# A change to a kernel

A Trainium2 kernel in raw Bass. Each change is traced through the code before it is run; then its result is given, and at the end why.

## The inputs

From the reference program:

~~~python
D_MODEL = 1024
BATCH = 1
SEQ = 512
DEPTH = 2
HEAD_DIM = 64
GRID_W = 64
MEM_LEN = 256
Q_BLOCK = 128
ROPE_THETA = 10000.0
EPS = 1e-6
NEG = -1e30
A_HEADS = 8
A_KV_HEADS = 2
B_HEADS = 8
B_KV_HEADS = 2
B_WINDOW = 128
C_HEADS = 8
C_Q_RANK = 256
C_KV_RANK = 128
C_NOPE = 64
C_ROPE = 32
C_V = 64
D_HEADS = 8
D_WIN_R = 8
D_WIN_C = 16
X_HEADS = 4
X_HEAD_DIM = 128
D_FF = -(-8 * D_MODEL // (3 * 256)) * 256
AB_SIZES = (A_HEADS * HEAD_DIM, A_KV_HEADS * HEAD_DIM, A_KV_HEADS * HEAD_DIM,
            B_HEADS * HEAD_DIM, B_KV_HEADS * HEAD_DIM, B_KV_HEADS * HEAD_DIM)
CD_SIZES = (C_Q_RANK, C_KV_RANK, C_ROPE,
            D_HEADS * HEAD_DIM, D_HEADS * HEAD_DIM, D_HEADS * HEAD_DIM)
IN_AB = sum(AB_SIZES)
IN_CD = sum(CD_SIZES)
MIX_AB = (A_HEADS + B_HEADS) * HEAD_DIM
MIX_CD = C_HEADS * C_V + D_HEADS * HEAD_DIM
DEPTH_2 = 1
N_BRANCH = 3
MIX_W = D_MODEL // 2
RWKV_HEAD = 64
RWKV_HEADS = MIX_W // RWKV_HEAD
RWKV_DECAY_RANK = 64
RWKV_A_RANK = 64
RWKV_G_RANK = 128
def setup_inputs(seed=0):
    out = dict(first_inputs(seed))
    for name, value in second_inputs(seed + 1).items():
        if name != "x":
            out[name + "_2"] = value
    return out
def setup_inputs(seed=0):
    import zlib
    import numpy as np
    out = dict(_drawn_inputs(seed))
    spreads = {}
    factors = {'g_mix': 2.736,
     'g_qa': 8.0,
     'g_ka': 8.0,
     'sink_b': 8.0,
     'g_cq': 8.0,
     'g_ckv': 5.859,
     'rpb_d': 4.681,
     'g_xq': 4.938,
     'g_mem': 3.441,
     'norm_mix_2': 3.113,
     'rw_w_up_2': 3.531,
     'rw_a0_2': 5.598,
     'rw_k_k_2': 64.0,
     'rw_k_a_2': 8.0,
     'rw_ln_w_2': 42.718,
     'rw_ln_b_2': 45.898,
     's5_a_re_2': 64.0,
     's5_a_im_2': 38.792,
     's5_b_re_2': 55.264,
     's5_b_im_2': 55.472,
     's5_c_re_2': 55.024,
     's5_c_im_2': 55.2,
     's5_log_step_2': 40.088,
     's5_b_glu_2': 64.0,
     'gla_norm_2': 7.718,
     'norm_mem_2': 8.0,
     'norm_xattn_2': 8.0,
     'norm_ffn_2': 17.846,
     'ffn_conv_b_2': 18.183,
     'norm_final_2': 7.995}
    for name, (base, spread) in spreads.items():
        noise = np.random.default_rng([zlib.crc32(name.encode()), seed]).standard_normal(out[name].shape)
        drawn = base * np.exp(spread * noise) if base else spread * noise
        out[name] = __import__('jax').numpy.asarray(drawn.astype(out[name].dtype))
    for name, factor in factors.items():
        out[name] = (out[name] * factor).astype(out[name].dtype)
    return out
~~~

## The kernel

This version passes the check below. Parts that the changes do not touch are left out, as marked.

~~~python
from contextlib import ExitStack
from dataclasses import dataclass
from typing import Any, Callable
import numpy as np
import concourse.bass as bass
from concourse import mybir
ALU = mybir.AluOpType
ACT = mybir.ActivationFunctionType
AX = mybir.AxisListType
F32 = mybir.dt.float32
P = 128
S = 512
D = 1024
DT = D // P
# ... lines 15 to 19 left out
CH = 64
# ... lines 21 to 25 left out
RING = 5
# ... lines 27 to 41 left out
MIX_ORDER = (0, 1, 2, 3, 4, 5, 6, 7, 8, 9, 12, 13, 10, 11)
# ... lines 43 to 92 left out
    pairs = head_pairs(64, 4)
# ... lines 94 to 129 left out
    up = np.concatenate([a['gla_gk_up_2'][0], np.zeros((16, 256), np.float32)])
    w.put(pack_columns(np.concatenate([up] * 4), seq(0, 256)))
    w.align(UNIT_BLOCKS)
    mixed = np.concatenate([seq(r0 + P * m, P) for m in MIX_ORDER])
# ... lines 134 to 167 left out
    at, out = 0, {}
# ... lines 169 to 208 left out
    at, out = 0, {}
# ... lines 210 to 243 left out
    rows = lambda f, fill, sign: np.concatenate([pad(64, fill), sign * f(lat).T, pad(16, fill), f(lat).T, pad(16, fill)])
# ... lines 245 to 250 left out
    def up(self, n=1):
        self.total += n
        return self.sem, n
    def at(self, n):
        return self.sem, self.base + n
    def now(self):
        return self.sem, self.total
SIGNALS = ['loaded', 'projected', 'freed', 'squared', 'summed', 'rooted', 'copied', 'normed', 'rotated',
           'scored', 'biased', 'maxed', 'exped', 'scaled', 'turned', 'turncopied', 'weighted', 'headout', 'biasin0', 'biasin1', 'biasin2', 'biasin3',
           'vec', 'act', 'pool', 'used', 'gated', 'merged', 'mixed',
           'output', 'prepared', 'resid_squared', 'accumulated',
# ... lines 262 to 264 left out
           'r_cum', 'r_dif', 'r_exp', 'r_g', 'r_kk', 'r_ln', 'r_low', 'r_masked', 'r_ms',
           'r_mv', 'r_mvp', 'r_r', 'r_rank', 'r_ranked', 'r_root', 'r_scored', 'r_sq', 'r_sum',
           'r_t', 'r_tok', 'r_tt', 'r_turned', 'r_u', 'r_u0', 'r_u0p', 'r_vb', 'r_w',
           'r_wp',
           'w_sum', 'w_p', 'w_p1', 'w_u', 'w_c', 'w_c11', 't_sum', 'd_x', 'd_freed', 's5_bt', 'conv_gate', 'conv_up',
# ... lines 270 to 276 stand in the diff
          'm_acc': 'r_O', 'm_read': 'r_T', 'y_sum': 'r_r', 'y_ms': 'r_rank', 'y_ln': 'r_ranked', 'y_root': 'r_root', 's5_u': 'r_scored', 'used_gain': 'r_sq', 'x_in0': 'r_sum', 'x_in1': 'r_t', 'x_in2': 'r_tok', 'x_in3': 'r_tt', 'x_in4': 'r_wp',
          'vec_in': 'r_turned', 'const_in': 'r_u', 'ropes_in': 'r_u0', 'opened': 'r_u0p', 'v_out': 'r_vb', 'c_v_out': 'r_w'}
def weave(*programs):
    due = [[next(p, None), n, p] for n, p in enumerate(programs)]
    due = [d for d in due if d[0] is not None]
    while due:
        first = min(due, key=lambda d: (d[0], d[1]))
        first[0] = next(first[2], None)
        if first[0] is None:
            due.remove(first)
class S5Tables:
# ... lines 288 to 290 left out
        self.net, self.s = net, net.s
# ... lines 292 to 299 left out
        for dst, src in ((self.small[:, :], self.net.s5_small_d), (self.big[:, :, :], self.net.s5_big_d)):
# ... lines 301 to 328 left out
        src = self.bb[:, j, :] if j < 2 else self.big[:, j - 2, :]
# ... lines 330 to 333 left out
        s, ps = self.s, self.net.ps
# ... lines 335 to 342 left out
    def dve(self, dve):
# ... lines 344 to 356 left out
        ts = lambda o, a, x, y, p, q: step(dve.tensor_scalar(o, a, x, y, p, q))
# ... lines 358 to 399 left out
            dve.tensor_tensor(part(self.bb[:, j, :]), part(self.bb[:, j, :]), tmp, op).then_inc(*s['mixed'].up())
            dve.wait_ge(*s['mixed'].at(j + 1))
            yield
        dve.tensor_scalar(self.big[:, 3, :], self.big[:, 3, :], -1.0, None, ALU.mult).then_inc(*s['mixed'].up())
# ... lines 404 to 406 left out
        dve.tensor_tensor(sq[:, 0, :], cos, cos, ALU.mult).then_inc(*s['vec'].up())
        dve.tensor_tensor(sq[:, 1, :], sin, sin, ALU.mult).then_inc(*s['vec'].up())
        dve.tensor_tensor(mag, mag, mag, ALU.mult).then_inc(*s['vec'].up())
        step(dve.tensor_tensor(sq[:, 2, :], cos, sin, ALU.mult))
        dve.tensor_tensor(pr, sq[:, 0, :], sq[:, 1, :], ALU.subtract).then_inc(*s['vec'].up())
# ... lines 412 to 417 left out
            dve.tensor_tensor(out, out, tmp, op).then_inc(*s['mixed'].up())
# ... lines 419 to 427 left out
                dve.tensor_scalar(self.ca[:, 1, :], self.ca[:, 0, :], -1.0, None, ALU.mult).then_inc(*s['vec'].up())
# ... lines 429 to 436 left out
            dve.tensor_tensor(new_re, re, c, ALU.mult).then_inc(*s['vec'].up())
            step(dve.tensor_tensor(x, im, d, ALU.mult))
            dve.tensor_tensor(new_re, new_re, x, ALU.subtract).then_inc(*s['vec'].up())
            if k == 6:
                yield
            dve.tensor_tensor(new_im, re, d, ALU.mult).then_inc(*s['vec'].up())
            step(dve.tensor_tensor(y, im, c, ALU.mult))
            step(dve.tensor_tensor(new_im, new_im, y, ALU.add))
            dve.tensor_tensor(sq[:, 0, :], pr, pr, ALU.mult).then_inc(*s['vec'].up())
            dve.tensor_tensor(sq[:, 1, :], pi, pi, ALU.mult).then_inc(*s['vec'].up())
            step(dve.tensor_tensor(sq[:, 2, :], pr, pi, ALU.mult))
            dve.tensor_tensor(pr, sq[:, 0, :], sq[:, 1, :], ALU.subtract).then_inc(*s['vec'].up())
# ... lines 449 to 467 left out
def pair_bank(i):
    return 4 - 4 * (i % 2)
# ... lines 470 to 472 left out
    def __init__(self, net, top, bottom, kb, gain=None, second=None, banks=None, heads=None, ready=None, ends=False):
        p, tag, half = net.place, net.names, top.shape[1]
        net.names += 1
        self.net, self.s, self.top, self.bottom, self.gain, self.second = net, net.s, top, bottom, gain, second
        self.banks, self.heads, self.ready = banks, heads, ready
# ... lines 478 to 480 left out
        self.ts, self.sums = p(f'hid_sums{tag}', [P, 3, half, 256], kb[0]), p(f'd_sums{tag}', [P, 2, 4, S], kb[1])
# ... lines 482 to 485 left out
        self.first = net.block_at // UNIT_BLOCKS
# ... lines 487 to 501 left out
        net, lo = self.net, slice(0, 256)
        if step == 1:
            net.await_units(pe, self.first, 0)
        top, _ = net.pair_units(self.first, 0)
# ... lines 506 to 514 left out
    def pe(self, pe, between=None, before_last=None):
        net, s, ts, sums, first, n_chunks = self.net, self.s, self.ts, self.sums, self.first, len(self.chunks)
# ... lines 517 to 568 left out
        net.block_at = (first + 2 * n_chunks * self.PAIRS) * UNIT_BLOCKS
        net.unit = first + 2 * n_chunks * self.PAIRS - 1
    LAST_AT = {1: (4, 0), 6: (4, 1), 7: (5, 0), 2: (6, 0), 4: (6, 1), 5: (1, 0), 3: (7, 0)}
    def last_region(self, name):
        bank, j = self.LAST_AT[name]
        return self.net.ps[:, bank, 256 * j:256 * j + 256]
    def last_pair_pe(self, pe, banks):
        net, s, ts, first, chunks = self.net, self.s, self.ts, self.first, self.chunks
        lo, hi, q, ones, ps = slice(0, 256), slice(256, 512), self.PAIRS - 1, net.c('ones'), net.ps
# ... lines 578 to 614 left out
        net, s, u, v, done, q = self.net, self.s, self.u, self.v, self.done, self.PAIRS - 1
        lo, hi, m, at = slice(0, 256), slice(256, 512), 2 * self.PAIRS - 2, self.last_region
        def add(t, part, y, signal='vec'):
# ... lines 618 to 624 left out
            dve.tensor_scalar(ms[:, part], net.ps[:, banks[n], part], 1.0 / D, EPS, ALU.mult, ALU.add).then_inc(*s['vec'].up())
# ... lines 626 to 629 left out
        dve.tensor_copy(u[:, :], at(1)).then_inc(*s['vec'].up())
        add(m, lo, at(1))
        dve.wait_ge(*s['vec'].now())
        dve.tensor_tensor(u[:, :], u[:, :], at(6), ALU.add).then_inc(*s['vec'].up())
# ... lines 634 to 636 left out
        dve.tensor_tensor(v[:, :], u[:, :], at(7), ALU.add).then_inc(*s['vec'].up())
# ... lines 638 to 665 left out
        net = self.net
# ... lines 667 to 669 left out
        net, s, m = self.net, self.s, DT - 2
# ... lines 671 to 691 left out
        net, s, n_chunks = self.net, self.s, len(self.chunks)
# ... lines 693 to 696 left out
        top, bottom = net.pair_units(self.first, g)
# ... lines 698 to 700 left out
        k, x, y, ts, lo, hi = self.chunks[c], self.top, self.bottom, self.ts, slice(0, 256), slice(256, 512)
        self.net.sum_rhs(dve, [x[:, k, lo], x[:, k, hi], y[:, k, lo], y[:, k, hi]],
                         [x[:, k, hi], ts[:, 0, k, :], ts[:, 1, k, :], ts[:, 2, k, :]], self.s['t_sum'])
    def dve(self, dve, between=None):
        net, s, n_chunks = self.net, self.s, len(self.chunks)
# ... lines 706 to 725 left out
            dve.tensor_copy(u[:, :], region(q, 0)).then_inc(*s['vec'].up())
# ... lines 727 to 730 left out
            dve.tensor_tensor(u[:, :], u[:, :], region(q, 1), ALU.add).then_inc(*s['vec'].up())
            dve.wait_ge(*s['w_p'].at(done(q, 2)))
            dve.wait_ge(*s['vec'].now())
            dve.tensor_tensor(v[:, :], u[:, :], region(q, 2), ALU.add).then_inc(*s['vec'].up())
# ... lines 735 to 760 left out
                    dve.tensor_scalar(net.root[:, :], net.sumsq[:, :], self.second(0), None, ALU.mult).then_inc(*s['vec'].up())
# ... lines 762 to 771 left out
    def act(self, act, between=None):
        net, s = self.net, self.s
# ... lines 774 to 786 left out
class MergeFill:
    BOTH, GATES = DT, DT // 2
    def __init__(self, net, ys, low, merged, sg, tmp, g, gate_rw, y_rw, sums):
        self.net, self.s, self.ps = net, net.s, net.ps
        self.ys, self.low, self.merged, self.sg, self.tmp, self.g = ys, low, merged, sg, tmp, g
        self.gate_rw, self.y_rw = gate_rw, y_rw
        self.s1, self.s2, self.s3 = (t[:, :] for t in sums)
        self.pairs, self.units = self.BOTH + self.GATES, []
# ... lines 795 to 807 left out
    def schedule(self, times, then, step, end):
# ... lines 809 to 814 left out
        for kind, i in self.items:
            if kind == 'pair':
                both = i < self.BOTH
                first, late = take(4), take(4 if both and i else 0)
# ... lines 819 to 825 left out
    def branch_pe(self, pe, b, due):
        s, net = self.s, self.net
        side = net.contract_steps(pe, self.ps[:, 6, :], net.tiles(self.ys[b // DT]), s['f_branch'])
        for k in range(4):
# ... lines 830 to 833 left out
            next(side)
        next(side, None)
    def pair_pe(self, pe, p, due):
        s, net = self.s, self.net
        steps, late, own = due
        both = p < self.BOTH
        yield steps[0]
        net.align(UNIT_BLOCKS)
# ... lines 842 to 848 stand in the diff
                yield from self.branch_pe(pe, 2 * p - 1, late)
# ... lines 850 to 855 left out
                    pe.wait_ge(*read)
# ... lines 857 to 862 stand in the diff
            yield from self.branch_pe(pe, 2 * p, own)
    def pe(self, pe):
        s, net = self.s, self.net
        for (kind, i), due in zip(self.items, self.due):
            if kind == 'pair':
# ... lines 868 to 879 left out
            else:
                if i == 0:
                    self.last_unit = net.block_at // UNIT_BLOCKS
                side = net.contract_steps(pe, self.ps[:, self.last_bank(i), :], net.tiles(self.y_rw), s['f_branch'])
                for k in range(4):
# ... lines 885 to 887 left out
                    if i == 1 and k == 0:
                        pe.wait_ge(*s['w_c11'].at(self.pairs))
                    if i == 2 and k == 0:
                        pe.wait_ge(*s['w_c'].at(2 * self.pairs))
# ... lines 892 to 897 left out
    def act(self, act):
        s = self.s
        for (kind, i), due in zip(self.items, self.due):
            if kind == 'pair':
# ... lines 902 to 908 left out
                act.activation(out[:, 0, 0:256], self.ps[:, 5, 0:256], ACT.Sigmoid).then_inc(*s['w_c11'].up())
# ... lines 910 to 912 left out
                act.activation(rest, rest, ACT.Sigmoid).then_inc(*s['f_sig'].up())
# ... lines 914 to 929 left out
    def pair_sums(self, dve, p, part):
        s, net = self.s, self.net
        u = self.units[p]
        top, bottom = net.ring[:, u % RING, :], net.ring[:, (u + 1) % RING, :]
        a11, a12, a21, a22 = top[:, 0:512], top[:, 512:1024], bottom[:, 0:512], bottom[:, 512:1024]
        if part == 0:
# ... lines 936 to 953 stand in the diff
        for part in range(2):
            self.pair_sums(dve, 0, part)
        for (kind, i), due in zip(self.items, self.due):
            if kind == 'pair':
                (steps, late, own), out = due, self.target(i)
# ... lines 959 to 964 left out
                    dve.wait_ge(*s['f_done'].at(2 * i - 1))
# ... lines 966 to 972 stand in the diff
                yield steps[7] + 0.9
                dve.wait_ge(*s['w_p'].at(7 * i + 4))
                dve.wait_ge(*s['w_u'].at(3 * i + 1))
                if late:
                    dve.wait_ge(*s['f_done'].at(2 * i))
# ... lines 978 to 983 stand in the diff
                    self.pair_sums(dve, i + 1, 0)
# ... lines 985 to 989 left out
                if follows:
                    self.pair_sums(dve, i + 1, 1)
# ... lines 992 to 1005 left out
class Evacuation:
    def __init__(self, net, early, late):
        self.net, self.s, self.base = net, net.s, net.s['v_out'].total
        self.early, self.late = ([(net.s['v_p'].at(n), *c) for n, *c in copies] for copies in (early, late))
    def act(self, act, copies):
        for wait, engine, dst, src in copies:
# ... lines 1012 to 1019 left out
    def done(self, late):
        return self.s['v_out'].sem, self.base + len(self.early) + (len(self.late) if late else 0)
# ... lines 1022 to 1055 left out
class Net:
# ... lines 1057 to 1112 left out
    def next_block(self, pe, n=1):
        u, j = divmod(self.block_at, UNIT_BLOCKS)
        if u != self.unit:
            pe.wait_ge(self.arrived[u % RING], 16 * (u // RING + 1))
            self.unit = u
        self.block_at += n
        return self.ring[:, u % RING, j * P:(j + n) * P]
    def release(self, mm):
# ... lines 1121 to 1128 stand in the diff
            mm = pe.matmul(out, w, r, start=(k == 0), stop=(k == len(rhs) - 1))
            if k == len(rhs) - 1:
                mm.then_inc(*signal.up())
            else:
                self.release(mm)
    def contract_steps(self, pe, out, rhs, signal, deferred=False):
        for k, r in enumerate(rhs):
            if deferred:
                pe.wait_ge(*self.s['prepared'].at(k + 1))
            w = self.next_block(pe)
            mm = pe.matmul(out, w, r, start=(k == 0), stop=(k == len(rhs) - 1))
            if k == len(rhs) - 1:
                mm.then_inc(*signal.up())
# ... lines 1142 to 1144 left out
    def group_steps(self, pe, bank, rhs, signal, deferred=False, ready='prepared'):
        for k, r in enumerate(rhs):
            if deferred:
                pe.wait_ge(*self.s[ready].at(k + 1))
# ... lines 1149 to 1152 left out
            if k == len(rhs) - 1:
                mm.then_inc(*signal.up())
# ... lines 1155 to 1158 left out
    def contract_tokens(self, pe, outs, lhs, n, signal, between=None):
        self.align(n)
        for k, tiles in enumerate(lhs):
# ... lines 1162 to 1164 left out
            for t, (out, l) in enumerate(zip(outs, tiles)):
                mm = pe.matmul(out, l, w, start=(k == 0), stop=(k == len(lhs) - 1))
                if k == len(lhs) - 1:
                    mm.then_inc(*signal.up())
# ... lines 1169 to 1592 left out
    def pair_units(self, first, i):
        u = first + 2 * i
        return self.ring[:, u % RING, :], self.ring[:, (u + 1) % RING, :]
    def await_units(self, engine, first, i):
        for u in (first + 2 * i, first + 2 * i + 1):
            engine.wait_ge(self.arrived[u % RING], 16 * (u // RING + 1))
    def sum_weights(self, dve, top, bottom, out, n, signal):
        s, w = self.s, n * P
        a11, a12, a21, a22 = top[:, 0:w], top[:, 4 * P:4 * P + w], bottom[:, 0:w], bottom[:, 4 * P:4 * P + w]
        s1, s2, s3, s4 = (out[:, j, 0:w] for j in range(4))
        dve.tensor_tensor(s1, a21, a22, ALU.add).then_inc(*s['vec'].up())
        first = s['vec'].now()
        dve.tensor_tensor(s3, a11, a21, ALU.subtract).then_inc(*s['vec'].up())
        dve.wait_ge(*first)
        dve.tensor_tensor(s2, s1, a11, ALU.subtract).then_inc(*s['vec'].up())
        dve.wait_ge(*s['vec'].now())
        dve.tensor_tensor(s4, a12, s2, ALU.subtract).then_inc(*signal.up())
    def sum_rhs(self, dve, b, t, signals):
        s = self.s
        b11, b12, b21, b22 = b
        t1, t2, t3, t4 = t
        for out, x, y in ((t1, b12, b11), (t2, b22, t1), (t4, b21, t2), (t3, t2, b11)):
# ... lines 1615 to 1621 stand in the diff
        bank = pair_bank(i) if bank is None else bank
        sw = sums[:, i % 2, :, :]
        lo, hi = slice(0, 256), slice(256, 512)
        a11, a12, a22 = (lambda k: half(top, k)), (lambda k: half(top, 4 + k)), (lambda k: half(bottom, 4 + k))
        sk = lambda j: (lambda k: half(sw[:, j, :], k))
        tk = lambda j: (lambda k: ts[:, j, k, :])
        self.await_units(pe, first, i + 1)
        if i >= 2:
            pe.wait_ge(*s['w_c11'].at(i - 1))
        p1, p6, p7, p5 = (0, a11, lambda k: h[:, k, lo], True), (1, sk(1), tk(1), True), (2, sk(2), tk(2), True), (3, sk(0), tk(0), True)
# ... lines 1632 to 1637 stand in the diff
                pe.wait_ge(*s['w_sum'].at(i + 1))
                if hold:
                    pe.wait_ge(*hold)
            if i == 0 and product in (p6, p7, p5, p4):
                pe.wait_ge(*s['t_sum'].at({p6: 2, p7: 3, p5: 1, p4: 4}[product]))
            if n == 2 and i >= 2:
                pe.wait_ge(*s['w_c'].at(2 * i - 2))
            if product is p2:
                if i:
                    pe.wait_ge(*s['w_u'].at(3 * i + 1))
                else:
                    pe.wait_ge(*s['w_p1'].at(1))
            if product in (p4, p3):
                pe.wait_ge(*s['w_u'].at(3 * i + (2 if product is p4 else 3)))
            for k in range(4):
                if i == 0 and product in (p1, p2):
                    pe.wait_ge(*s['prepared'].at(k + (1 if product is p1 else 5)))
                mm = pe.matmul(ps[:, bank + at, 0:256], w(k), x(k), start=start and k == 0, stop=k == 3, skip_group_check=not start)
                if k == 3:
                    mm.then_inc(*s['w_p'].up())
                elif n == 6 and k == 1:
                    self.unit_done(mm, first + 2 * i + 4)
        self.block_at = (first + 2 * i + 4) * UNIT_BLOCKS
        self.unit = first + 2 * i + 3
    def two_steps(self, pe, i, unit, sums, ts, banks, hold=0):
        s, ps, h = self.s, self.ps, self.h
        top, bottom = self.ring[:, unit % RING, :], self.ring[:, (unit + 1) % RING, :]
        half = lambda w, k: w[:, k * P:(k + 1) * P]
        lo, hi = slice(0, 256), slice(256, 512)
        a, b = banks
        sk = lambda j: (lambda k: half(sums[j], k))
        tk = lambda j: (lambda k: ts(j, k))
        p1, p6 = (a, lo, lambda k: half(top, k), lambda k: h[:, k, lo]), (a, hi, sk(1), tk(1))
        p7, p5 = (b, lo, sk(2), tk(2)), (b, hi, sk(0), tk(0))
        p2 = a, lo, lambda k: half(top, 4 + k), lambda k: h[:, 4 + k, lo]
        p4 = b, lo, lambda k: half(bottom, 4 + k), tk(3)
        p3 = b, hi, sk(3), lambda k: h[:, 4 + k, hi]
        for u in (unit, unit + 1):
            pe.wait_ge(self.arrived[u % RING], 16 * (u // RING + 1))
        for n, (bank, part, w, x) in enumerate((p1, p6, p7, p5, p2, p4, p3)):
            if n == 1:
                pe.wait_ge(*s['w_s2'].at(i + 1))
            if n == 4:
                pe.wait_ge(*s['w_u'].at(3 * i + 1))
            if n == 5:
                pe.wait_ge(*s['w_u'].at(3 * i + 3))
            if n == 6:
                pe.wait_ge(*s['w_s4'].at(i + 1))
            for k in range(4):
                mm = pe.matmul(ps[:, bank, part], w(k), x(k), start=n in (0, 2) and k == 0, stop=k == 3, skip_group_check=True)
                if k == 3:
                    mm.then_inc(*s['w_p'].up())
                elif n == hold and k == 0:
                    self.unit_done(mm, unit)
                elif n == 6 and k == 1:
                    self.unit_done(mm, unit + 2)
                if k == 3 and n == 6:
                    self.block_at, self.unit = (unit + 2) * UNIT_BLOCKS, unit + 1
                if k % 2:
                    yield
    def two_sums(self, dve, i, unit, sums, part):
        s = self.s
        top, bottom = self.ring[:, unit % RING, :], self.ring[:, (unit + 1) % RING, :]
        a11, a12, a21, a22 = top[:, 0:512], top[:, 512:1024], bottom[:, 0:512], bottom[:, 512:1024]
        s1, s2, s3, s4 = sums
# ... lines 1703 to 1749 left out
    def sums_up(self, dve, i, first, sums):
# ... lines 1751 to 1753 left out
        top, bottom = self.pair_units(first, i + 1)
# ... lines 1755 to 1767 left out
    def copy_first(self, act, i, p1, bank=None):
# ... lines 1769 to 1772 left out
        act.activation(p1, self.ps[:, pair_bank(i) if bank is None else bank, 0:256], ACT.Copy).then_inc(*s['w_p1'].up())
# ... lines 1774 to 1780 left out
    def rhs_sums(self, dve, ts):
# ... lines 1782 to 1785 left out
        dve.tensor_tensor(t1, b12, b11, ALU.subtract).then_inc(*s['t_sum'].up())
        dve.wait_ge(*s['t_sum'].at(made + 1))
        dve.tensor_tensor(t2, b22, t1, ALU.subtract).then_inc(*s['t_sum'].up())
        dve.wait_ge(*s['t_sum'].at(made + 2))
        dve.tensor_tensor(t3, t2, b11, ALU.subtract).then_inc(*s['t_sum'].up())
        dve.tensor_tensor(t4, b21, t2, ALU.subtract).then_inc(*s['t_sum'].up())
    def residual_fill(self, src):
        def fill(pe, step):
            for m in ((0,), (1,), (2, 3))[step]:
                self.residual_pe(pe, m, src, 0)
# ... lines 1796 to 1802 stand in the diff
        pe.wait_ge(*self.s['x_add'].at(5))
        for k in range(DT):
            pe.wait_ge(*self.s['x_g'].at(k + 1))
            mm = pe.matmul(self.ps[:, 0, :], self.next_block(pe), hg[:, k, :], start=(k == 0), stop=(k == DT - 1))
            if k == DT - 1:
                mm.then_inc(*self.s['projected'].up())
            else:
                self.release(mm)
# ... lines 1811 to 1818 stand in the diff
            self.residual_act(act, m, xsq)
            act.activation(hg[:, m, :], self.x[:, m, :], ACT.Copy, scale=gain(m)).then_inc(*self.s['x_g'].up())
        self.root_act(act, 2)
    def plain_dve(self, dve, gain, xsq, ms, w, first, sums, ts):
# ... lines 1823 to 1825 left out
        self.sums_up(dve, 0, first, sums)
        self.root_dve(dve, 2, ms[:, :], w[:, :])
        self.scale_tiles(dve, self.tiles(self.x), gain, self.tiles(self.h), self.root[:, :])
        dve.wait_ge(*self.s['prepared'].now())
# ... lines 1830 to 1836 left out
    def gated(self, src, gain, hid, down, beside=None):
# ... lines 1838 to 1840 left out
        sums, ts = p(f'w_sums{tag}', [P, 2, 4, S], 44), p(f'h_sums{tag}', [P, 4, 4, 256], 60)
        u, v, c12, c21, c22 = (p(f'{n}{tag}', [P, 256], 76 + j) for j, n in enumerate(('u2', 'u3', 'c12_', 'c21_', 'c22_')))
        sg, p1 = self.sumsq, p(f'p1_{tag}', [P, 256], 42)
        hg, xsq = p(f'x_gained{tag}', [P, DT, S], 12), p(f'g_xsq{tag}', [P, 2, S], 100)
        ms, w = p(f'g_mean{tag}', [P, S], 104), p(f'g_w{tag}', [P, S], 106)
        first = self.ffn_unit(src)
# ... lines 1847 to 1857 stand in the diff
                        beside.direct_products(pe)
            @block.scalar
            def _(act):
                other = beside.act(act) if beside else iter(())
                self.plain_act(act, xsq, gain, hg)
                self.copy_first(act, 0, p1[:, :])
                act.wait_ge(*s['prescaled'].at(1))
                act.activation(sg[:, :], sg[:, :], ACT.Silu).then_inc(*s['gated'].up(2))
                next(other, None)
                for i in range(FT - 1):
# ... lines 1868 to 1871 left out
                    act.activation(sg[:, 0:256], ps[:, pair_bank(i), 0:256], ACT.Silu).then_inc(*s['w_c11'].up())
# ... lines 1873 to 1876 left out
            def _(dve):
                self.plain_dve(dve, gain, xsq, ms, w, first, sums, ts)
                dve.wait_ge(*s['projected'].at(1))
                dve.tensor_tensor(sg[:, :], ps[:, 0, :], self.root[:, :], ALU.mult).then_inc(*s['prescaled'].up())
                dve.wait_ge(*s['projected'].at(2))
                dve.tensor_tensor(hid[:, 0, :], ps[:, 1, :], self.root[:, :], ALU.mult).then_inc(*s['prescaled'].up())
                dve.wait_ge(*s['prescaled'].at(2))
# ... lines 1884 to 1891 left out
                for i in range(FT - 1):
# ... lines 1893 to 1897 left out
                    else:
                        opened = self.open_down(dve, down)
# ... lines 1900 to 1911 left out
    def tiles(self, buf, n=None, first=0):
        return [buf[:, i, :] for i in range(first, n or buf.shape[1])]
    def heads_opening(self, q, k, v, groups):
# ... lines 1915 to 1918 left out
        hg, xsq = p('x_gained_ab', [P, DT, S], 78), p('xsq_ab', [P, 2, S], 94)
        x_ms, x_w, swapped = p('x_mean_ab', [P, S], 98), p('x_w_ab', [P, S], 100), p('swapped_ab', [P, 3, S], 102)
        tiles = [(self.v('g_qa'), 0, q[:, i, :]) for i in range(4)] + [(self.v('g_ka'), 0, k[:, 0, :])]
# ... lines 1922 to 2278 left out
    def cross(self, out, mem_d, g_mem, g_x, heads_n, dv):
# ... lines 2280 to 2288 left out
        late = self.cross_inputs(out, mem, mem_d, g_mem, g_x, k, v, q, groups)
        self.attention(groups, 92 if nh == 4 else 124, 4, None, self.residual_fill(self.tiles(o)), late=late)
        return o
    def first_block(self):
# ... lines 2293 to 2296 left out
        for i in range(2):
            o = self.cross(src, self.mem_d, lambda k: self.v('g_mem', DT * i + k), lambda k: self.v('g_xq', DT * i + k), 4, P)
            hid = self.place(f'hid{i}', [P, FT, S], 0)
            self.gated(self.tiles(o), lambda k: self.v('g_ffn', DT * i + k), hid,
# ... lines 2301 to 2305 left out
    def rwkv_gates(self, at):
        s, ps = self.s, self.ps
# ... lines 2308 to 2314 stand in the diff
                    for read in self.shift_read[5]:
                        pe.wait_ge(*read)
# ... lines 2317 to 2334 stand in the diff
        s, ps = self.s, self.ps
        r, v = rkv[:, i, :], rkv[:, 8 + i, :]
        btok, ktok, vtok = tok
# ... lines 2338 to 2360 left out
        def blocks(bank, lhs, rhs, signal, across=0):
            for j, c in chunks:
                mm = pe.matmul(ps[rows((c + across) % 2), bank, col(j, c)], lhs(j, c), rhs(j, c), start=True, stop=True)
            mm.then_inc(*signal.up())
# ... lines 2365 to 2708 left out
    def rwkv_beside_merge(self, ys, rkv, low, merged):
        s, ps, p = self.s, self.ps, self.place
        sw, a = p('sw', [P, 4, S], 16), p('a_rw', [P, 4, S], 24)
        g, y = p('g_rw', [P, 4, S], 132), p('y_rwkv', [P, 4, S], 42)
        tok = [self.x[:, 0:4, :], self.x[:, 4:8, :], p('vtok', [P, 4, S], 94)]
# ... lines 2714 to 2718 left out
        gap, pair, period = 4.15, 38.75, 7
        begin = 16
        scan = begin + 4 * pair + 3
        out = scan + NC * period + 1
        def open_out(dve):
            self.mem_free = s['f_done'].at(3 * DT)
            ready = [s['f_add'].at(DT + i + 1) for i in range(DT)]
# ... lines 2726 to 2745 left out
        gates_pe, gates_act = self.rwkv_gates(0)
        with self.phase() as block:
            @block.tensor
            def _(pe):
                weave(gates_pe(pe, low[:, 0, :]),
                      *(self.pair_pe(pe, i, begin + pair * i, rkv, b, tok, gap) for i in range(4)),
# ... lines 2752 to 2758 stand in the diff
                weave(*(self.pair_dve(dve, i, begin + pair * i, rkv, sw, a, rkt, pc, b, gap) for i in range(4)),
                      self.scan_dve(dve, scan, period, sw, pc, st, sa, y),
# ... lines 2761 to 2770 left out
    def s5_inputs(self, down, both, square, t, u, y, qk, go, gd, v, m, z, o, cneg, phases):
# ... lines 2772 to 2780 left out
        pairs = [(a, p) for a in range(2) for p in range(8)]
        rows = lambda g: slice(32 * (g % 4), 32 * (g % 4) + 32)
        with self.phase() as block:
            @block.tensor
            def _(pe):
# ... lines 2786 to 2838 left out
                side = columns()
# ... lines 2840 to 3155 left out
    def gla_beside_rwkv(self, u, y_s5, y, qk, go, gd, v, rkv, low):
        s, ps, p = self.s, self.ps, self.place
        ts, pr, df = self.h_sums, p('shift', [P, 4, S + 1], 94), p('shift_diff', [P, 2, S], 104)
# ... lines 3159 to 3165 left out
        sums, t_of = [rw_sums[:, j, :] for j in range(4)], lambda j, k: ts[:, j, k, :]
        dst = [(self.tiles(rkv) + self.tiles(low))[m] for m in MIX_ORDER]
        pairs, lo, hi = len(dst) // 2, slice(1, 257), slice(257, 513)
        banks = lambda i: (6, 7) if i % 2 == 0 else (4, 5)
        slot = lambda n: n % 4
        begin = lambda i: 28.1 + 12.1 * (i - 1) if i else 2
        with self.phase() as block:
# ... lines 3173 to 3178 left out
            def _(pe):
                def shifted():
                    self.align(UNIT_BLOCKS)
                    self.shift_units = []
                    for i in range(pairs):
# ... lines 3184 to 3198 left out
                        for k, _ in enumerate(self.two_steps(pe, i, self.shift_units[i], sums, t_of, banks(i))):
                            yield begin(i) + 0.865 * k
                weave(self.gla_pe(pe, qk, gd, v, att, kt, st, sq), shifted())
            @block.scalar
            def _(act):
                def shifted():
                    for i in range(pairs):
# ... lines 3206 to 3211 stand in the diff
                    yield 45
                    act.wait_ge(*self.h_summed)
                    act.activation(self.h[:, 0:4, 256:512], ts[:, 0, :, :], ACT.Copy).then_inc(*s['act'].up())
                    self.t1_moved = s['act'].now()
# ... lines 3216 to 3223 left out
            def _(dve):
                def shifted():
# ... lines 3226 to 3228 left out
                    for i in range(pairs):
# ... lines 3230 to 3247 left out
                        for n in (2 * i, 2 * i + 1):
                            dve.tensor_tensor(df[:, n % 2, :], pr[:, slot(n), 0:S], pr[:, slot(n), 1:S + 1],
                                              ALU.subtract).then_inc(*s['vec'].up())
                            dve.wait_ge(*s['vec'].now())
                            dve.scalar_tensor_tensor(out=dst[n], in0=df[:, n % 2, :], scalar=self.v('mu', MIX_ORDER[n]),
                                                     in1=pr[:, slot(n), 1:S + 1], op0=ALU.mult, op1=ALU.add).then_inc(*s['mixed'].up())
# ... lines 3254 to 3262 left out
                def residual():
                    for k in range(DT):
                        yield 40.4 + 5 * k
# ... lines 3266 to 3273 stand in the diff
                               7: [s['w_c'].at(2 * last + 2)]}
            self.gla_read = s['g_ms'].at(4)
# ... lines 3276 to 3278 left out
    def conv_gated(self, src, gain, hid, down):
        s, ps, p = self.s, self.ps, self.place
        sums, ts = p('c_sums', [P, 2, 4, S], 44), p('c_h_sums', [P, 4, 4, 256], 60)
# ... lines 3282 to 3284 left out
        hg, xsq = p('c_gained', [P, DT, S], 12), p('c_xsq', [P, 2, S], 100)
        ms, w = p('c_mean', [P, S], 104), p('c_w', [P, S], 106)
        first = self.ffn_unit(src)
# ... lines 3288 to 3298 stand in the diff
                    t = FT * j + f
                    if f >= 2:
                        act.wait_ge(*s['mixed'].at(f - 1))
                    act.activation(cv[:, f % 2, j, :], xs[:, f % 2, j, :], ACT.Identity, bias=self.v('conv_b', t),
                                   scale=self.v('conv', 2 * 2 * FT + t)).then_inc(*s['scaled'].up())
                def gate(f):
                    act.wait_ge(*s['conv_gate'].at(f + 1))
                    if f >= 2:
                        act.wait_ge(*s['mixed'].at(f - 1))
# ... lines 3308 to 3313 left out
                for i in range(FT - 1):
# ... lines 3315 to 3322 left out
                    act.activation(xs[:, f % 2, 0, lo], ps[:, pair_bank(i), 0:256], ACT.Copy).then_inc(*s['w_c11'].up())
# ... lines 3324 to 3330 left out
            def _(dve):
                self.plain_dve(dve, gain, xsq, ms, w, first, sums, ts)
                for j in range(2):
                    dve.wait_ge(*s['projected'].at(j + 1))
# ... lines 3335 to 3355 left out
                for i in range(FT - 1):
# ... lines 3357 to 3361 left out
                    else:
                        opened = self.open_down(dve, down)
# ... lines 3364 to 3439 left out
~~~

## The check

Each version is built for the chip and then run in the instruction-level simulator with its race detector on. The run must end, and the outputs must be finite and agree with the reference within bounds. A version can fail by a data race, a semaphore race, a deadlock, NaN or inf, wrong values, a read of memory that it has not written, or a refusal by the build. The simulator fills memory that was never written with NaN and refuses most reads of bytes that still belong to an earlier tile.

## Change 1, to the kernel above

~~~diff
--- before.py
+++ after.py
@@ -270,7 +270,7 @@
            's5_loaded', 's5_in', 's5_mod', 's5_dem', 's5_out', 's5_y', 's5_glu',
            'g_in', 'g_neg', 'g_soft', 'g_cum', 'g_exp', 'g_dec', 'g_turned', 'g_kt', 'g_scored', 'g_att', 'g_intra', 'g_inter',
            'x_p', 'x_add', 'x_g', 'm_in', 'm_sq', 'm_sum', 'm_ln', 'm_root', 'm_ready', 'k_p', 'k_out', 'q_p', 'q_out', 'v_p',
-           'w_s2', 'w_s4', 'g_fin', 'x_sum', 'x_ln', 'x_root', 'prescaled', 'g_upd', 'g_st', 'g_y', 'g_add', 'g_sq', 'g_sum', 'g_ms', 'g_ln', 'g_root', 'g_gate']
+           'w_s2', 'w_s3', 'w_s4', 'g_fin', 'x_sum', 'x_ln', 'x_root', 'prescaled', 'g_upd', 'g_st', 'g_y', 'g_add', 'g_sq', 'g_sum', 'g_ms', 'g_ln', 'g_root', 'g_gate']
 SHARED = {'x_scaled': 'biasin0', 'x_kept': 'biasin1', 'x_back': 'biasin2', 'l_p': 'r_A', 'l_out': 'r_Bt', 'l_copy': 'r_G', 'c_sq': 'r_K', 'c_sum': 'r_O', 'c_ln': 'r_T', 'c_root': 'r_Tt',
           'c_norm': 'r_cum', 'c_q': 'r_dif', 'c_raw': 'r_exp', 'c_rot': 'r_g', 'c_mix': 'r_kk', 'c_k': 'r_ln', 'c_kout': 'r_low',
           'c_v': 'r_masked', 'kr_rot': 'r_ms', 'kr_done': 'r_mv', 'kr_sum': 'r_wp', 'kr_raw': 'r_sum', 'rope_in': 'r_mvp',
@@ -842,7 +842,7 @@
         unit = net.block_at // UNIT_BLOCKS
         self.units.append(unit)
         t_of = lambda j, k: net.h_sums[:, j, k, :] if j else net.h[:, k, 256:512]
-        side = net.two_steps(pe, p, unit, [self.s1, self.s2, self.s3, self.s2], t_of, (5, 7), 2 if late else 0)
+        side = net.two_steps(pe, p, unit, [self.s1, self.s2, self.s3, self.s3], t_of, (5, 7), 2 if late else 0)
         for k in range(14):
             if k == 4 and late:
                 net.block_at, net.unit = unit * UNIT_BLOCKS - 4, unit - 1
@@ -857,6 +857,7 @@
             elif k == 4:
                 for read in ([s['w_c'].at(2 * p)] if p else net.shift_read[7]):
                     pe.wait_ge(*read)
+                pe.wait_ge(*s['w_s3'].at(p + 1))
             next(side)
         next(side, None)
         if both:
@@ -936,18 +937,18 @@
             for n in (u, u + 1):
                 dve.wait_ge(net.arrived[n % RING], 16 * (n // RING + 1))
             dve.wait_ge(*(s['w_p'].at(7 * p - 3) if p else net.pairs_done))
-            dve.wait_ge(*(s['w_s2'].at(p) if p else net.t1_moved))
+            dve.wait_ge(*(s['w_s4'].at(p) if p else net.t1_moved))
             dve.tensor_tensor(self.s1, a21, a22, ALU.add).then_inc(*s['vec'].up())
-            self.s1_made = s['vec'].now()
-            dve.tensor_tensor(self.s3, a11, a21, ALU.subtract).then_inc(*s['vec'].up())
+            dve.wait_ge(*s['vec'].now())
+            dve.tensor_tensor(self.s2, self.s1, a11, ALU.subtract).then_inc(*s['w_s2'].up())
         elif part == 1:
             if p:
                 dve.wait_ge(*s['w_p'].at(7 * p))
-            dve.wait_ge(*self.s1_made)
-            dve.tensor_tensor(self.s2, self.s1, a11, ALU.subtract).then_inc(*s['w_s2'].up())
+            dve.tensor_tensor(self.s3, a11, a21, ALU.subtract).then_inc(*s['w_s3'].up())
         else:
             dve.wait_ge(*s['w_s2'].at(p + 1))
-            dve.tensor_tensor(self.s2, a12, self.s2, ALU.subtract).then_inc(*s['w_s4'].up())
+            dve.wait_ge(*s['w_p'].at(7 * p + 3))
+            dve.tensor_tensor(self.s3, a12, self.s2, ALU.subtract).then_inc(*s['w_s4'].up())
     def dve(self, dve):
         s, ps, lo, hi = self.s, self.ps, slice(0, 256), slice(256, 512)
         yield 1
@@ -966,7 +967,6 @@
                 dve.tensor_copy(a_hi, ps[:, 5, lo]).then_inc(*s['vec'].up())
                 dve.wait_ge(*s['vec'].now())
                 dve.tensor_tensor(a_hi, a_hi, ps[:, 5, hi], ALU.add).then_inc(*s['w_u'].up())
-                self.pair_sums(dve, i, 2)
                 if late:
                     yield late[3] + 0.9
                     self.merge(dve, 2 * i - 1, 6, self.sg[:, 1, :], self.shaped(i - 1))
@@ -978,6 +978,7 @@
                 dve.tensor_tensor(b_hi, a_hi, ps[:, 7, lo], ALU.add).then_inc(*s['w_u'].up())
                 dve.wait_ge(*s['w_u'].at(3 * i + 2))
                 dve.tensor_tensor(b_hi, b_hi, ps[:, 7, hi], ALU.add).then_inc(*s['w_u'].up())
+                self.pair_sums(dve, i, 2)
                 follows = i + 1 < self.pairs and i + 1 != self.BOTH
                 if follows:
                     yield steps[9] + 0.5
@@ -1121,8 +1122,10 @@
         if self.s['used'].total < self.unit:
             mm.then_inc(*self.s['used'].up(self.unit - self.s['used'].total))
     unit = stage = 0 - 1
-    def contract(self, pe, out, rhs, signal, deferred=False, ready='prepared'):
+    def contract(self, pe, out, rhs, signal, deferred=False, ready='prepared', between=None):
         for k, r in enumerate(rhs):
+            if between and k == len(rhs) - 2:
+                between()
             if deferred:
                 pe.wait_ge(*self.s[ready].at(k + 1))
             w = self.next_block(pe)
@@ -1615,7 +1618,17 @@
             if out is not t1 and out is not t3:
                 dve.wait_ge(*signals.now())
             dve.tensor_tensor(out, x, y, ALU.subtract).then_inc(*signals.up())
-    def products_up(self, pe, i, first, sums, ts, h, hold=None, bank=None, middle=None):
+    def first_product(self, pe, first, h):
+        s = self.s
+        self.await_units(pe, first, 0)
+        top = self.pair_units(first, 0)[0]
+        pe.wait_ge(*s['x_add'].at(DT))
+        for k in range(4):
+            pe.wait_ge(*s['prepared'].at(k + 1))
+            mm = pe.matmul(self.ps[:, pair_bank(0), 0:256], top[:, k * P:(k + 1) * P], h[:, k, 0:256], start=(k == 0), stop=(k == 3))
+            if k == 3:
+                mm.then_inc(*s['w_p'].up())
+    def products_up(self, pe, i, first, sums, ts, h, hold=None, bank=None, middle=None, opened=False):
         s, ps = self.s, self.ps
         top, bottom = self.pair_units(first, i + 1)
         half = lambda w, k: w[:, k * P:(k + 1) * P]
@@ -1632,6 +1645,8 @@
         p2, p4, p3 = (0, a12, lambda k: h[:, 4 + k, lo], False), (2, a22, tk(3), False), (3, sk(3), lambda k: h[:, 4 + k, hi], False)
         for n, product in enumerate((p1, p6, p7, p5, p2, p4, p3) if i else (p1, p2, p6, p7, p5, p4, p3)):
             at, w, x, start = product
+            if opened and n == 0:
+                continue
             if middle and n == 4:
                 middle()
             if n == 1:
@@ -1796,7 +1811,7 @@
         return fill
     def ffn_unit(self, src):
         return -(-(self.block_at + (DT - 2) * len(src)) // UNIT_BLOCKS)
-    def plain_pe(self, pe, src, hg):
+    def plain_pe(self, pe, src, hg, first):
         for m in range(DT):
             self.residual_pe(pe, m, src, 1 if m < 4 else None)
         self.align(UNIT_BLOCKS)
@@ -1811,8 +1826,8 @@
             if k == 3:
                 self.root_pe(pe, 2)
         pe.wait_ge(*self.s['x_add'].at(6))
-        self.contract(pe, self.ps[:, 1, :], self.tiles(hg), self.s['projected'])
-        pe.wait_ge(*self.s['x_add'].at(DT))
+        self.contract(pe, self.ps[:, 1, :], self.tiles(hg), self.s['projected'],
+                      between=lambda: self.first_product(pe, first, self.h))
     def plain_act(self, act, xsq, gain, hg):
         act.preload_act_table_set('natural_log_exp_and_others')
         for m in range(DT):
@@ -1847,11 +1862,11 @@
         with self.phase() as block:
             @block.tensor
             def _(pe):
-                self.plain_pe(pe, src, hg)
+                self.plain_pe(pe, src, hg, first)
                 for i in range(FT - 1):
                     if i == 1:
                         pe.wait_ge(*s['freed'].at(1))
-                    self.products_up(pe, i, first, sums, ts, self.h, s['s5_bt'].at(i - 13) if beside and 14 <= i <= 18 else None)
+                    self.products_up(pe, i, first, sums, ts, self.h, s['s5_bt'].at(i - 13) if beside and 14 <= i <= 18 else None, opened=i == 0)
                     if beside and 12 <= i < 16:
                         beside.transposed(pe, i - 12)
                     if beside and i == 16:
@@ -2308,7 +2323,7 @@
         def pe_(pe, lw):
             for m in range(8):
                 yield at + 0.9 * m
-                pe.wait_ge(*s['r_low'].at(2))
+                pe.wait_ge(*self.low_ready)
                 if m == 0:
                     pe.wait_ge(*self.gla_read)
                 if m == 4:
@@ -2317,18 +2332,14 @@
                 if m >= 5:
                     pe.wait_ge(*s['r_ranked'].at(m - 4))
                 self.contract(pe, ps[:, m % 5, :], [lw], s['r_rank'])
-        def act_(act, low, sw, a):
+        def act_(act, sw, a):
             yield at
-            for ready in self.low_mixed:
-                act.wait_ge(*ready)
-            act.activation(low[0:64, 0, :], low[0:64, 0, :], ACT.Tanh).then_inc(*s['r_low'].up())
-            act.activation(low[:, 1, :], low[:, 1, :], ACT.Sigmoid).then_inc(*s['r_low'].up())
             for m in range(8):
                 yield at + 1 + 0.9 * m
                 i, (dst, bias) = m // 2, ((sw, 'w0'), (a, 'a0'))[m % 2]
                 act.wait_ge(*s['r_rank'].at(m + 1))
-                if m == 1:
-                    act.wait_ge(*self.gla_gated)
+                if m % 2:
+                    act.wait_ge(*self.gla_gated[i])
                 act.activation(dst[:, i, :], ps[:, m % 5, :], ACT.Sigmoid, bias=self.v(bias, i)).then_inc(*s['r_ranked'].up())
         return pe_, act_
     def pair_pe(self, pe, i, at, rkv, b, tok, gap):
@@ -2752,7 +2763,7 @@
                       self.scan_pe(pe, scan, period, rkv, sw, a, tok, rkt, st, sa), self.out_pe(pe, out, y, sq), fill.pe(pe))
             @block.scalar
             def _(act):
-                weave(gates_act(act, low, sw, a), *(self.pair_act(act, i, begin + pair * i, b, tok, gap) for i in range(4)),
+                weave(gates_act(act, sw, a), *(self.pair_act(act, i, begin + pair * i, b, tok, gap) for i in range(4)),
                       self.scan_act(act, scan, period, y), self.out_act(act, out, y, sq, var), fill.act(act))
             @block.vector
             def _(dve):
@@ -3206,6 +3217,11 @@
                         if i:
                             yield begin(i) + 3.5
                             self.two_act(act, i, p1[:, :], None, banks(i), 0)
+                        if i == pairs - 1:
+                            yield begin(i) + 5
+                            for m, rows, f in ((12, 64, ACT.Tanh), (13, P, ACT.Sigmoid)):
+                                act.wait_ge(*s['mixed'].at(MIX_ORDER.index(m) + 1))
+                                act.activation(low[0:rows, m - 12, :], low[0:rows, m - 12, :], f).then_inc(*s['r_low'].up())
                         yield begin(i) + 8.7
                         self.two_act(act, i, None, pr[:, slot(2 * i), lo], banks(i), 1, s['mixed'].at(2 * i - 2) if i >= 2 else None)
                 def moved():
@@ -3266,8 +3282,8 @@
                         dve.scalar_tensor_tensor(out=self.x[:, k, :], in0=self.x[:, k, :], scalar=self.v('g_final', k),
                                                  in1=self.sumsq[:, :], op0=ALU.mult, op1=ALU.mult).then_inc(*s['x_scaled'].up())
                 weave(residual(), self.gla_dve(dve, qk, zm, ab, cum, ep, en, pc, att, st, y, sq, ms, w, go), shifted(), gated())
-            self.low_mixed = [s['mixed'].at(MIX_ORDER.index(m) + 1) for m in (12, 13)]
-            self.gla_gated = s['g_fin'].at(4)
+            self.low_ready = s['r_low'].at(2)
+            self.gla_gated = [s['g_fin'].at(i + 1) for i in range(4)]
             last = pairs - 1
             self.x_final, self.pairs_done = s['x_scaled'].now(), s['w_p'].at(7 * last + 4)
             self.shift_read = {5: [s['w_c11'].at(last), s['w_c'].at(2 * last)], 6: [s['w_c11'].at(last + 1)],
@@ -3288,11 +3304,11 @@
         with self.phase() as block:
             @block.tensor
             def _(pe):
-                self.plain_pe(pe, src, hg)
+                self.plain_pe(pe, src, hg, first)
                 for i in range(FT - 1):
                     if i == 1:
                         pe.wait_ge(*s['copied'].at(2))
-                    self.products_up(pe, i, first, sums, ts, self.h)
+                    self.products_up(pe, i, first, sums, ts, self.h, opened=i == 0)
             @block.scalar
             def _(act):
                 def scaled(f, j):
~~~

### Trace

1. Hunks in order.
   - SIGNALS gains 'w_s3'.
   - `MergeFill.pair_pe` passes `[s1, s2, s3, s3]` to `two_steps` and adds a PE wait on w_s3 at k == 4.
   - `pair_sums` now makes s1 and s2 in part 0, s3 in part 1, and s4 into s3 in part 2. The part 2 call moves after the last w_u.
   - `contract` gains a `between` hook.
   - `first_product` is new: ring units, PSUM bank 4 columns 0:256, w_p. `products_up` gains `opened`, which skips n == 0.
   - `plain_pe` takes `first` and runs `first_product` inside its second contraction, where the final x_add(DT) wait moves too.
   - `gated` and `conv_gated` pass `first` and `opened=i == 0`.
   - The Tanh and Sigmoid on `low` move into the gla phase, with `low_ready`. `gla_gated` becomes a list of four.

2. The new semaphore. The printed SIGNALS rows hold roughly 120 names, and three rows are left out. The 256 semaphores that the Trainium skill's overview gives are those on the core, of which some are reserved. One more name shows no overflow in the printed lines, though the exact total cannot be formed.

3. MergeFill, PE side. `two_steps` yields twice per product, so step k == 4 is the first half of n = 2, which is p7 reading `sums[2]` = s3.
   - The new `pe.wait_ge(*s['w_s3'].at(p + 1))` stands before `next(side)` at that step. The head of the if chain holding `elif k == 4` is left out; taken as separate from the late branch, every pair gets the wait.
   - p6 reads s2 after w_s2(p+1). p5 reads s1, which the DVE finished before it made s2.
   - p3 reads s3 as s4 after w_s4(p+1).

4. MergeFill, DVE side, p = 0, 1 and 11.
   - p = 0: the old waits on `pairs_done` and `t1_moved` precede all three buffer writes, as before.
   - p = 1, part 0: w_p(4) says pair 0's p6 and p5 have read s2 and s1. w_s4(1) says the DVE's own read of s2 for s4 is over. The wait on vec orders s1 before s2.
   - p = 1, part 1: w_p(7) says pair 0's p3 has read s3.
   - Part 2 for pair p waits w_p(7p+3), so p7 has read s3 before s4 overwrites it.
   - p = 11: the waits are w_p(74), w_s4(11) and w_p(77), which have the same meaning for pair 10.

5. Can the later part 2 deadlock the pair? PE p4 waits w_u(3i+3), and part 2 follows that increment on the DVE. p3 waits w_s4(i+1) after p4. Part 2 itself needs only w_s2, earlier on the DVE, and w_p(7i+3), earlier on PE. The ring units stay held: `unit_done(mm, unit + 2)` sits on n == 6, after the w_s4 wait, so a12 is read before release. No cycle.

6. `low` in the gla phase. MIX_ORDER puts 12 at index 10 and 13 at index 11, so ACT waits mixed(11) and mixed(12). Both come from pair 5 on the DVE. ACT places this at pair 6, after pair 5's copies, so no cycle is visible. Tiles m - 12 are 0 and 1, and the row counts 64 and 128 match the removed lines. The PE later waits `low_ready`, r_low(2), before reading.

7. `gla_gated[i]` guards `a[:, i, :]` one slice at a time. Whether slice i lies under exactly the data released by g_fin(i+1) depends on placements in lines that are left out. It stays open.

8. `first_product`: which ring unit does it read? `ffn_unit` returns the ceiling of (block_at + 6·len(src)) over UNIT_BLOCKS. That is the first unit after the residual blocks, once `self.align(UNIT_BLOCKS)` has run.
   - In `plain_pe` the two contractions over hg follow the align, eight blocks each. A ring slot is 1024 columns wide, or eight blocks of 128. The first contraction eats unit `first` and the second eats unit `first + 1`.
   - `products_up` with i = 0 uses `top, bottom = self.pair_units(first, i + 1)`, so units first+2 and first+3. It ends with `self.block_at = (first + 2 * i + 4) * UNIT_BLOCKS`, which agrees. `sums_up` also uses `self.pair_units(first, i + 1)`.
   - `first_product` writes `self.await_units(pe, first, 0)` and `top = self.pair_units(first, 0)[0]`, which is unit `first`. The callers pass `first` unshifted.
   So p1 of pair 0 is computed from the weights of the first contraction, not from a11 of unit first+2. Since `if opened and n == 0: continue` drops the right p1, nothing replaces it.

9. Is unit `first` still in its slot at that point? `between` runs at k == 6 of the second contraction.
   - Its matmul at k = 0 takes a block of unit first+1, so `next_block` sets self.unit = first+1. `release` then does `mm.then_inc(*self.s['used'].up(self.unit - self.s['used'].total))` if used is still below. That raises used to first+1, which tells the loader that unit `first` is free.
   - With RING = 5 the next tenant of the slot is unit first+5, and the FT - 1 pairs of units that follow make it exist. The loader's lines are left out, but `used` counts released units and the arrived counts put first+5 in slot first % 5.
   - The PE waits `arrived[first % RING]` only for 16·(first//5 + 1), the count of unit `first`. That passed long before, and it does not cover the refill.
   - The five matmuls k = 1..5, plus the waits for x_add(DT) and prepared, lie between the release and these reads. The refill DMA may be in flight or done.
   No semaphore orders the four weight reads of `first_product` against that DMA write. The Trainium skill's DMA page has the full completion count as the ordering an author gets; the wait here is for the older load.

10. The rest of `first_product`. Bank 4 is free by x_add(DT), and it starts its own group there while bank 1's group is open; the two banks differ. The x_add and prepared producers (residual, root from the first contraction, `scale_tiles`) precede the DVE's projected waits, so no deadlock. w_p still gets seven increments for pair 0. Both `gated` and `conv_gated` have the same unit fault.

11. Weighing. The MergeFill reordering closes by the waits on w_s3, w_s4 and w_p, and the move of `low` closes by r_low. The fault is in `first_product`: it reads unit `first` after that unit's release, unordered with the load of unit first+5. Even without the refill, the product would use the wrong weights and spoil the values. The race is met at the access itself, while the wrong values would show only when the outputs are compared. The forecast is a data race on the weight ring in SBUF between the PE reads and the refill DMA.

Verdict before the run: it fails with a data race (chance of passing: 3 in 100).

### Result

The version failed with a data race.

~~~text
RaceCondition: Single-core race (core 0)
READ(ring) without proper synchronization with prior op WRITE(ring) that updates unit_arrived1 to 144, but this READ only waited on unit_arrived1 >= 128. The prior op is SDMA packets on HWDGE queue of SP (qSPDynamicHW) engines 0,1,2,3,4,5,6,7,8,9,10,11,12,13,14,15 (#54 on engine 0).
Prior Instruction I-4276 :  SP DMACopy wait:S[used]>=37 out=[dt.float32@ring_set+1024:[[5120, 128], [1, 1024]]] in=[dt.float32@stream_dram_set+5373952:[[1024, 128], [1, 1024]]] queue=qSPDynamicHW mode=Copy oob_is_err=True cce_op=AluOpType.bypass single_packet=False ant_dge_precooked=True  update:S[unit_arrived1]+=16
Current Instruction I-2687 :  PE Matmult wait:S[prepared]>=17 out=[dt.float32@ps_set+2048:[[4096, 128], [1, 256]]] in=[dt.float32@h_set:[[4096, 128], [1, 256]], dt.float32@ring_set+1024:[[5120, 128], [1, 128]]] start_tensor_calc=True stop_tensor_calc=False tile_size=(128, 128) tile_position=(0, 0) 
~~~

## Trying a fix

Steps 8 and 9 found this. `first` is unit 36: slot 1, count 128. The DMA waiting `used>=37` brings unit 41, count 144. The I-2687 read is `first_product` at k = 0. A repair must supply unit `first + 2`, shared by both callers; moving `release` would leave wrong weights.

~~~diff
--- before.py
+++ after.py
@@ -1621,6 +1621,6 @@
     def first_product(self, pe, first, h):
         s = self.s
-        self.await_units(pe, first, 0)
-        top = self.pair_units(first, 0)[0]
+        self.await_units(pe, first, 1)
+        top = self.pair_units(first, 1)[0]
         pe.wait_ge(*s['x_add'].at(DT))
         for k in range(4):
~~~

Units 38 and 39 are the pair that `products_up` uses for i = 0. They are released only inside the pair products, so no refill meets the early reads. Their loads need at most `used>=35`, which precedes the second contraction, so the wait cannot block. The seven w_p increments stay. The remaining risk is a fault hidden behind this one, chiefly the four separate `gla_gated` counts, which rest on left-out placements. A pass is likely. Chance of passing: 83 in 100.

The patched version passed the check.

The run confirms that reading unit `first + 2` removes the race and that the outputs agree with the reference; the patched version was not run on a chip. The patch cures the fault and gives up none of the early product. "so the wait cannot block" is too strong: `await_units` can still wait for an arrival, though not in a deadlock. That the loads need `used>=35` is inferred from I-4276, since the loader lines are left out.

## Why change 1 failed

A ring read is safe only between the arrival of its own unit and that unit's release. The simulator's message reports the missing order: nothing puts this read before the write that refills the slot. A wait for 144 would order the two the other way and hand the read unit 41. Before the change, p1 was issued in `products_up`, after `self.await_units(pe, first, i + 1)` and before `unit_done` released its pair.

A chip would be harmed: even with no refill the weight block is wrong, and `opened` skips the right p1.

The trace in hindsight. The forecast was right. Steps 8 and 9 decided it, and both hold.

Step 9 inferred the refill from left-out loader lines; the message confirms it. Step 3 assumed the form of an if chain whose head is left out, and step 7 left the `gla_gated` slices open. The failing run settles neither, but the patched version keeps those lines and passed the simulator. Step 8's wrong values were not run separately; the patched version has neither that fault nor the race.

To carry over. When a matmul is hoisted ahead of its loop, recompute its ring unit from the index offset the loop uses (here `i + 1`), and check that the unit's slot has not been released before the new read.
